# A change to a kernel

A Trainium2 kernel in Tile. Each change is traced through the code before it is run; then its result is given, and at the end why.

## The inputs

From the reference program:

~~~python
D_MODEL = 2048
BATCH = 1
SEQ = 256
DEPTH = 1
DEC_BATCH = 8
DEC_SEQ = 1
PAST_LEN = 2048
PAGE_SIZE = 128
D_MIX = D_MODEL
D_GROUP = D_MIX // 4
RWKV_D = D_GROUP
RWKV_HD = 64
RWKV_H = RWKV_D // RWKV_HD
RWKV_R_DECAY = 96
RWKV_R_A = 96
RWKV_R_GATE = 256
RWKV_PROJ = 3 * RWKV_D + RWKV_R_DECAY + RWKV_R_A + RWKV_R_GATE
RWKV_SPLITS = (RWKV_D, 2 * RWKV_D, 3 * RWKV_D, 3 * RWKV_D + RWKV_R_DECAY, 3 * RWKV_D + RWKV_R_DECAY + RWKV_R_A)
RWKV_LN_EPS = 64e-5
S5_D = D_GROUP
S5_CH = 16
S5_G = S5_D // S5_CH
S5_N = 64
GDN_D = D_GROUP
GDN_HD = 128
GDN_H = GDN_D // GDN_HD
GDN_CONV = 4
GDN_CHUNK = 64
GDN_PROJ = 4 * GDN_D + 2 * GDN_H
LRU_D = D_MIX - RWKV_D - S5_D - GDN_D
LRU_BLOCKS = 8
LRU_BS = LRU_D // LRU_BLOCKS
LRU_CONV = 4
LRU_C = 8.0
LRU_PROJ = 2 * LRU_D
IN_SPLITS = (RWKV_PROJ, RWKV_PROJ + S5_D, RWKV_PROJ + S5_D + GDN_PROJ)
N_IN = RWKV_PROJ + S5_D + GDN_PROJ + LRU_PROJ
D_FF = 5632
FFN_CONV = 3
NORM_EPS = 1e-6
F32 = jnp.float32
~~~

The reference program's inputs, by name, type and shape:

~~~text
x_prompt: float32 [1, 256, 2048]
x_sample: float32 [8, 1, 2048]
c_prompt: float32 [1, 2048]
c_sample: float32 [8, 2048]
state_rwkv_wkv: float32 [1, 8, 8, 64, 64]
state_rwkv_shift: float32 [1, 8, 1984]
state_s5_re: float32 [1, 8, 32, 64]
state_s5_im: float32 [1, 8, 32, 64]
state_gdn: float32 [1, 8, 4, 128, 128]
state_gdn_conv: float32 [1, 8, 3, 1536]
state_lru_h: float32 [1, 8, 512]
state_lru_conv: float32 [1, 8, 3, 512]
state_ffn_conv: float32 [1, 8, 2, 11264]
ada_w: float32 [1, 2048, 12288]
ada_b: float32 [1, 12288]
norm1_g: float32 [1, 2048]
norm2_g: float32 [1, 2048]
final_g: float32 [2048]
w_in: float32 [1, 2048, 5576]
w_out: float32 [1, 2048, 2048]
rwkv_mu: float32 [1, 1984]
rwkv_w0: float32 [1, 512]
rwkv_w_up: float32 [1, 96, 512]
rwkv_a0: float32 [1, 512]
rwkv_a_up: float32 [1, 96, 512]
rwkv_g_up: float32 [1, 256, 512]
rwkv_k_k: float32 [1, 512]
rwkv_k_a: float32 [1, 512]
rwkv_r_k: float32 [1, 8, 64]
rwkv_ln_w: float32 [1, 512]
rwkv_ln_b: float32 [1, 512]
s5_lambda_re: float32 [1, 32, 64]
s5_lambda_im: float32 [1, 32, 64]
s5_log_dt: float32 [1, 32]
s5_b_re: float32 [1, 32, 64, 16]
s5_b_im: float32 [1, 32, 64, 16]
s5_c_re: float32 [1, 32, 16, 64]
s5_c_im: float32 [1, 32, 16, 64]
s5_d: float32 [1, 512]
s5_glu_w: float32 [1, 512, 512]
s5_glu_b: float32 [1, 512]
gdn_conv_w: float32 [1, 4, 1536]
gdn_a_log: float32 [1, 4]
gdn_dt_bias: float32 [1, 4]
gdn_norm_w: float32 [1, 128]
lru_conv_w: float32 [1, 4, 512]
lru_conv_b: float32 [1, 512]
lru_wr: float32 [1, 8, 64, 64]
lru_br: float32 [1, 512]
lru_wi: float32 [1, 8, 64, 64]
lru_bi: float32 [1, 512]
lru_lambda: float32 [1, 512]
ffn_w_up: float32 [1, 2048, 11264]
ffn_conv_w: float32 [1, 3, 11264]
ffn_conv_b: float32 [1, 11264]
ffn_w_down: float32 [1, 5632, 2048]
~~~

## The kernel

This version passes the check below. Parts that the changes do not touch are left out, as marked.

~~~python
import math
from itertools import chain
from contextlib import ExitStack
import numpy as np
import concourse.bass as bass
import concourse.tile as tile
from concourse import mybir
F32 = mybir.dt.float32
F32R = mybir.dt.float32r
I32 = mybir.dt.int32
AF = mybir.ActivationFunctionType
OP = mybir.AluOpType
PSUM = bass.MemoryType.PSUM
D = 2048
LP = 256
NB = 8
NT = LP + NB
P = 128
KT = D // P
DFF = 5632
FT = DFF // P
UNIT = 8
SLOT = 4 * NT
CH = 128
LOG2E = 1.4426950408889634
MAGIC = 12582912.0
TWO_PI = 2.0 * math.pi
EXP_H = math.exp(-0.5)
def _fm(v):
    v = np.asarray(v)
    return v.reshape(-1, P).T
def _two_pi_parts():
    c1 = np.float32(6.28125)
    c2 = np.float32(np.float64(TWO_PI) - np.float64(c1))
    c2 = np.float32(np.round(float(c2) * 2.0 ** 21) / 2.0 ** 21)
    c3 = np.float32(TWO_PI - float(c1) - float(c2))
    return float(c1), float(c2), float(c3)
def _constants():
    s = np.arange(P)[:, None]
    t = np.arange(P)[None, :]
    one = np.float32
# ... lines 42 to 53 left out
    vals = [1e-6, 1e-12, 64e-5, math.pi / 2, math.log(128.0 ** -0.5), 0.0]
    parts["val"] = np.broadcast_to(np.array(vals, dtype=one)[None, :], (P, len(vals)))
    return parts
def _where(parts):
    at, n = {}, 0
    for k, v in parts.items():
        at[k] = (n, v.shape[1])
        n += v.shape[1]
    return at, n
_IN_BLOCKS = 44
_IN_ORDER = list(range(44))
def _in_columns():
    cols = []
    base_s5 = 1984
    base_gdn = base_s5 + 512
    base_lru = base_gdn + 2056
    for i in range(4):
        cols.append(list(range(base_s5 + i * P, base_s5 + (i + 1) * P)))
    for i in range(8):
        cols.append(list(range(base_lru + i * P, base_lru + (i + 1) * P)))
    cols.append(list(range(1536, 1632)) + [-1] * 32)
    cols.append(list(range(1632, 1728)) + list(range(base_gdn + 2048, base_gdn + 2056)) + [-1] * 24)
    for i in range(2):
        cols.append(list(range(1728 + i * P, 1728 + (i + 1) * P)))
    for first in (512, 0, 1024):
        for i in range(4):
            cols.append(list(range(first + i * P, first + (i + 1) * P)))
    for first in (512, 0, 1024, 1536):
        for i in range(4):
            cols.append(list(range(base_gdn + first + i * P, base_gdn + first + (i + 1) * P)))
    return cols
def _pick(m, cols):
    idx = np.array(cols)
    out = np.zeros(m.shape[:-1] + (len(cols),), m.dtype)
    ok = idx >= 0
    out[..., ok] = m[..., idx[ok]]
    return out
def _rwkv_cols():
    cols = _in_columns()
    return [[c if c < 1984 else -1 for c in cols[n]] for n in range(12, 28)]
def _params(i):
    g = {k: np.asarray(v) for k, v in i.items()}
    rw = np.stack([_pick(g["rwkv_mu"][0], c) for c in _rwkv_cols()], 1)
    out = {
        "n1": _fm(g["norm1_g"][0]), "n2": _fm(g["norm2_g"][0]), "nf": _fm(g["final_g"]),
# ... lines 99 to 104 left out
        "s5d": np.tile(g["s5_d"][0].reshape(16, 32).T, (4, 1)),
# ... lines 106 to 108 left out
        "galog": np.broadcast_to(np.tile(g["gdn_a_log"][0], 3)[None, :], (P, 12)),
        "gdtb": np.broadcast_to(np.tile(g["gdn_dt_bias"][0], 3)[None, :], (P, 12)),
# ... lines 111 to 115 left out
def _ffn_params(i):
    g = {k: np.asarray(v) for k, v in i.items()}
    out = {
        "fcw": np.concatenate([_fm(_ff_cols(g["ffn_conv_w"][0][k])) for k in range(3)], 1),
        "fcb": _fm(_ff_cols(g["ffn_conv_b"][0])),
    }
    return out
def _ada_cols(m):
    t = m.reshape(m.shape[:-1] + (6, KT, P))
    first = []
    for j in range(8):
        first += [t[..., 0, 2 * j, :], t[..., 0, 2 * j + 1, :], t[..., 1, 2 * j, :], t[..., 1, 2 * j + 1, :]]
    rest = [t[..., s, k, :] for s in (2, 3, 4, 5) for k in range(KT)]
    return np.concatenate(first + rest, -1)
def _gdn_cols(v):
    return np.concatenate([v[..., 512:1024], v[..., 0:512], v[..., 1024:1536]], -1)
def _ff_cols(v):
    t = v.reshape(v.shape[:-1] + (2, FT, P))
    t = np.moveaxis(t, -3, -2)
    return t.reshape(v.shape)
def _stream(blocks):
    n = blocks.shape[0]
    pad = -n % UNIT
    if pad:
        blocks = np.concatenate([blocks, np.zeros((pad, P, P), blocks.dtype)], 0)
    b = blocks.reshape(-1, UNIT, P, P)
    return np.ascontiguousarray(b.transpose(0, 2, 1, 3)).reshape(-1, P, UNIT * P)
def _layout(inputs):
    i = {k: np.asarray(v) for k, v in inputs.items()}
# ... lines 145 to 151 left out
    cT = np.zeros((P, KT, 32), c.dtype)
    cT[:, :, :9] = c.T.reshape(KT, P, 9).transpose(1, 0, 2)
    a["c"] = cT
    aw = _ada_cols(i["ada_w"][0]).reshape(D, 96, 4, 32)
    early = aw[:, :32].reshape(8, 2, P, 8, 4, 4, 32).transpose(3, 0, 2, 1, 5, 4, 6)
    late = aw[:, 32:].reshape(KT, P, 4, 16, 2, 2, 32).transpose(2, 0, 4, 1, 5, 3, 6)
    a["ada"] = np.concatenate([early.reshape(64, P, 1024), late.reshape(128, P, 1024)], 0)
    w = np.concatenate([_pick(i["w_in"][0], col) for col in _in_columns()], 1)
    w = w.reshape(KT, P, _IN_BLOCKS, P)
    first = w[:, :, :4].transpose(0, 2, 1, 3).reshape(-1, P, P)
    rest = w[:, :, _IN_ORDER[4:]].transpose(2, 0, 1, 3).reshape(-1, P, P)
    a["win"] = _stream(np.concatenate([first, rest], 0))
    wo = i["w_out"][0].reshape(4, 4, P, KT, P)[[1, 3, 0, 2]].reshape(16, P, KT, P)
    wa = wo[:12].transpose(2, 0, 1, 3).reshape(-1, P, P)
    wb = wo[12:].transpose(2, 0, 1, 3).reshape(-1, P, P)
    a["wout"] = _stream(np.concatenate([wa, wb], 0))
    up = _ff_cols(i["ffn_w_up"][0]).reshape(KT, P, 2 * FT, P)
    a["wup"] = _stream(up.transpose(2, 0, 1, 3).reshape(-1, P, P))
    dn = i["ffn_w_down"][0].reshape(FT, P, KT, P)
    a["wdn"] = _stream(dn.transpose(2, 0, 1, 3).reshape(-1, P, P))
# ... lines 172 to 179 left out
    a["glu"] = np.ascontiguousarray(i["s5_glu_w"][0].reshape(4, P, 512).transpose(1, 0, 2))
    h0 = np.stack([i["state_s5_re"][0], i["state_s5_im"][0]], 0)
    a["s5h0"] = np.ascontiguousarray(h0.reshape(2, NB, 16, P).transpose(3, 0, 2, 1))
    lw = z(P, 2, 4, P)
# ... lines 184 to 195 left out
    sh = i["state_rwkv_shift"][0]
    a["rsh0"] = np.ascontiguousarray(np.stack([_pick(sh, col).T for col in _rwkv_cols()], 1))
    st = i["state_rwkv_wkv"][0].reshape(NB, 4, 2, 64, 64)
    a["rwst"] = np.ascontiguousarray(st.transpose(2, 3, 1, 0, 4).reshape(P, 4, NB, 64))
# ... lines 200 to 205 left out
_OUT_SHAPES = {
# ... lines 207 to 216 left out
def _unlayout(o):
# ... lines 218 to 229 left out
    def ungdn(v):
        return np.concatenate([v[..., 512:1024], v[..., 0:512], v[..., 1024:]], -1)
# ... lines 232 to 236 left out
    def unff(v):
        t = v.reshape(v.shape[:-1] + (FT, 2, P))
        return np.moveaxis(t, -2, -3).reshape(v.shape)
    fc = unff(o["o_fc"].transpose(2, 1, 0).reshape(10, 2 * DFF))
    fcp = fc[None, None, :2]
    fcs = np.stack([unff(o["o_fcs"].transpose(2, 1, 0).reshape(NB, 2 * DFF)), fc[2:]], 1)[None]
    c = np.ascontiguousarray
    return tuple(c(v) for v in (
        yp, ys,
        rw, rsh[None, :1], s5[0][None, :1], s5[1][None, :1], gd, gcp, lh[None, :1], lc, fcp,
        rws, rsh[None, 1:], s5[0][None, 1:], s5[1][None, 1:], gds, gcs, lh[None, 1:], lcs, fcs))
_SMALL = ((32, "ks", 16), (96, "km", 7), (288, "kl", 6))
TABLES = (0, 0, 1, 1, 2, 2, 3, 3, 3)
WEAVE = 4
PART, WP, HL, NA = 4, 6, 3, 12
FILL_TRI = {"r": (10, 9, 6, 6, 6), "g": (10, 6, 6, 6, 6)}
QUEUES = ('sync',) * 6
FILL_R = (2, 4, 4)
FILL_G = (8, 6)
FIRST = 4
WU = 5
TE = {32: ((0, 0), (0, 0), (0, 0)), 64: ((0,), (0,), (0,))}
POOL_PAIRS = (3, 6)
HF2 = 3
FILL_O = (6, 3)
class _Kernel:
    def __init__(self, ctx, tc, a):
        self.ctx, self.tc, self.a = ctx, tc, a
        nc = self.nc = tc.nc
        self.V, self.S, self.T, self.G = nc.vector, nc.scalar, nc.tensor, nc.gpsimd
        self.const = ctx.enter_context(tc.tile_pool(name="const", bufs=1))
        self.acc = ctx.enter_context(tc.tile_pool(name="acc", bufs=4, space=PSUM))
        self.adaps = ctx.enter_context(tc.tile_pool(name="adaps", bufs=1, space=PSUM))
        self.mxps = ctx.enter_context(tc.tile_pool(name="mxps", bufs=3, space=PSUM))
        self.wp = ctx.enter_context(tc.tile_pool(name="wp", bufs=WP))
        self.hp = ctx.enter_context(tc.tile_pool(name="hl", bufs=HL))
        self.small = ctx.enter_context(tc.tile_pool(name="small", bufs=2))
        self.filler = iter(())
    def constants(self):
        nc, a = self.nc, self.a
        parts = _constants()
        at, n = _where(parts)
        cst = self.const.tile([P, n], F32, name="cst")
        nc.sync.dma_start(cst, a["cst"])
        self.c = {k: cst[:, o:o + w] for k, (o, w) in at.items()}
        at, n = _PRM
        prm = self.const.tile([P, n], F32, name="prm")
# ... lines 284 to 286 left out
        ones = self.const.tile([P, P], F32, name="ones")
        self.V.memset(ones, 1.0)
        self.ones = ones
    def A(self, name, *dims, pool=None):
        n = int(np.prod(dims))
        pool = pool or self.ap
        t = pool.tile([P, SLOT], F32, name=name, tag=pool.name)
        return _shape(t[:, :n], dims)
    def B(self, *dims):
        t = self.trp.tile([P, 16 * P], F32, name="big")
        return _shape(t[:, :int(np.prod(dims))], dims)
    def mx(self, name, *dims):
        t = self.mxps.tile([P, 512], F32, name=name, tag="mx")
        n = int(np.prod(dims))
        return _shape(t[:, :n], dims)
    def sm(self, name, *dims):
        n = int(np.prod(dims))
        w, tag, bufs = [c for c in _SMALL if n <= c[0]][0]
        t = self.keep.tile([P, w], F32, name=name, tag=tag, bufs=bufs)
        return _shape(t[:, :n], dims)
    def packed(self, name, *shapes):
        sizes = [int(np.prod(d)) for d in shapes]
        t = self.sm(name, sum(sizes))
        at = np.cumsum([0] + sizes)
        return [_shape(t[:, at[j]:at[j + 1]], d) for j, d in enumerate(shapes)]
    def blk(self, name, n):
        return self.hf.tile([P, 2 * NT + 2], F32, name=name, tag="hf")[:, :n]
    def mul(self, o, x, y):
        self.V.tensor_tensor(o, x, y, op=OP.mult)
    def add(self, o, x, y):
        self.V.tensor_tensor(o, x, y, op=OP.add)
    def sub(self, o, x, y):
        self.V.tensor_tensor(o, x, y, op=OP.subtract)
    def stt(self, o, x, s, y, op0=OP.mult, op1=OP.add):
        self.V.scalar_tensor_tensor(o, x, s, y, op0=op0, op1=op1)
    def ts(self, o, x, s1, s2=None, op0=OP.mult, op1=None):
        if op1 is None:
            self.V.tensor_scalar(o, x, s1, None, op0=op0)
        else:
            self.V.tensor_scalar(o, x, s1, s2, op0=op0, op1=op1)
    def act(self, o, x, f, bias=0.0, scale=1.0):
        return self.S.activation(o, x, f, bias=bias, scale=scale)
    def copy(self, o, x):
        self.S.copy(o, x)
    def cmul(self, ore, oim, xre, xim, yre, yim, t1, t2, pool=None):
        e, t3, t4 = (self.G, *pool) if pool else (self.V, t1, t2)
        self.mul(t1, xre, yre)
        self.mul(t2, xim, yim)
        self.sub(ore, t1, t2)
        e.tensor_tensor(t3, xre, yim, op=OP.mult)
        e.tensor_tensor(t4, xim, yre, op=OP.mult)
        e.tensor_tensor(oim, t3, t4, op=OP.add)
    def exp_exact(self, o, x, n, t):
        k, r, q, e = t("k", n), t("r", n), t("q", n), t("e", n)
        self.ts(r, x, -87.0, 88.0, op0=OP.max, op1=OP.min)
        self.ts(k, r, LOG2E, MAGIC, op0=OP.mult, op1=OP.add)
        self.ts(k, k, MAGIC, op0=OP.subtract)
        self.stt(r, k, -0.693359375, r)
        self.stt(r, k, 2.12194440e-4, r)
        self.ts(q, r, 1.0 / 5040.0)
        for c in (1.0 / 720.0, 1.0 / 120.0, 1.0 / 24.0, 1.0 / 6.0, 0.5, 1.0):
            self.stt(q, q, c, r, op0=OP.add, op1=OP.mult)
        self.ts(e.bitcast(I32), k, 127.0, 8388608.0, op0=OP.add, op1=OP.mult)
        self.stt(o, q, 1.0, e, op0=OP.add, op1=OP.mult)
    def log1p_small(self, o, x, t1, t2):
        self.ts(t1, x, 2.0, op0=OP.add)
        self.V.reciprocal(t2, t1)
        self.mul(t1, x, t2)
        self.mul(t2, t1, t1)
        self.ts(o, t2, 1.0 / 15.0)
        for c in (1.0 / 13.0, 1.0 / 11.0, 1.0 / 9.0, 1.0 / 7.0, 1.0 / 5.0, 1.0 / 3.0):
            self.stt(o, o, c, t2, op0=OP.add, op1=OP.mult)
        self.stt(o, o, 1.0, t1, op0=OP.add, op1=OP.mult)
        self.ts(o, o, 2.0)
    def softplus(self, o, y, t1, t2, t3):
        self.act(t1, y, AF.Abs)
        self.act(t3, t1, AF.Exp, scale=-1.0)
        self.log1p_small(o, t3, t1, t2)
        self.stt(o, y, 0.0, o, op0=OP.max, op1=OP.add)
    def reduce_2pi(self, o, x, k, near=None):
        c1, c2, c3 = _two_pi_parts()
        self.ts(k, x if near is None else near, 1.0 / TWO_PI, MAGIC, op0=OP.mult, op1=OP.add)
        self.ts(k, k, MAGIC, op0=OP.subtract)
        self.stt(o, k, -c1, x)
        self.stt(o, k, -c2, o)
        self.stt(o, k, -c3, o)
    def sincos(self, s, c, r, t):
        pi = 3.1415925
        self.ts(t, r, -pi, pi, op0=OP.max, op1=OP.min)
        self.act(s, t, AF.Sin)
        self.act(t, t, AF.Abs)
        self.act(c, t, AF.Sin, bias=self.eps["hpi"], scale=-1.0)
    def s5_tables(self):
        nc, p = self.nc, self.p
        scratch = self.A("s5t", SLOT)
        used = [0]
        def t(name, n):
            used[0] += n
            return scratch[:, used[0] - n:used[0]]
# ... lines 386 to 448 left out
        for h in range(2):
# ... lines 450 to 453 left out
            for tau in range(4):
                if tau == 3:
                    for ri in range(2):
                        self.V.tensor_copy(ab[ri][:, :, 3, :], bb[:, ri, qs])
                else:
                    self.cmul(ab[0][:, :, tau], ab[1][:, :, tau], bb[:, 0, qs], bb[:, 1, qs],
                              b8(3 - tau, 0), b8(3 - tau, 1), u5, u6, (u7, u8))
            for ri in range(2):
                for g in range(2):
                    ps = self.mx("wbps", 4, P)
                    for j in range(4):
                        self.T.transpose(ps[:, j], ab[ri][:, 4 * g + j].rearrange("p t c -> p (t c)"),
                                         self.c["ident"])
                    self.copy(self.s5wb[ri][:, 8 * h + 4 * g:8 * h + 4 * g + 4], ps)
                    yield
        ca = [self.A(f"ca{h}", 8, 4, 32) for h in range(2)]
# ... lines 470 to 508 left out
    def s5(self):
        nc, p = self.nc, self.p
        U = self.A("s5u", 4, NT, pool=self.xp)
# ... lines 512 to 518 left out
        Z = self.A("s5z", 4, NT, pool=self.xp)
        Zp = Z[:, :, :LP].rearrange("p n (j t) -> p n j t", t=4)
        for h in range(2):
# ... lines 522 to 559 left out
            HS = [self.A(f"hs{ri}", 8, 73) for ri in range(2)]
# ... lines 561 to 593 left out
    def lru(self):
        nc, p = self.nc, self.p
        sp, l1, l2, l3, l4, neg, pos, dbl = self.packed("lrus", *[(4,)] * 8)
        self.ts(l4, p["lam"], -1.0)
        self.softplus(sp, l4, l1, l2, l3)
        self.ts(neg, sp, -8.0)
        self.ts(pos, sp, 8.0)
        self.ts(dbl, sp, -16.0)
        cv0 = self.sm("lcv0", 4, 3, NB)
        nc.gpsimd.dma_start(cv0, self.a["lruc0"])
        h0 = self.sm("lh0", 4, NB)
        nc.gpsimd.dma_start(h0, self.a["lruh0"])
        w = self.A("lw", 2, 4, P)
        nc.gpsimd.dma_start(w, self.a["lruw"])
        cw = p["lcw"].rearrange("p (k n) -> p k n", n=4)
        pre, pt = self.sm("lpre", 4, NB), self.sm("lpt", 4, NB)
        self.conv_state(pre, pt, cv0, cw, 3, 4)
        raw = self.sm("lraw", 4, 11)
        xc = self.A("lxc", 4, NT, pool=self.xp)
        for n in range(4):
            ps = self.proj(4 + n)
            self.conv(xc[:, n], ps, [cw[:, k, n:n + 1] for k in range(4)], p["lcb"][:, n:n + 1])
            self.copy(raw[:, n], ps[:, LP - 3:])
        self.add(xc[:, :, LP:], xc[:, :, LP:], pre)
        self.conv_out(raw, cv0, "o_lc", "o_lcs", 3, 4, "lcso")
        gate = self.A("lgate", 4, NT, pool=self.xp)
        for n in range(4):
            self.act(gate[:, n], self.proj(8 + n), AF.Gelu_apprx_tanh)
        r, ig = self.A("lr", 4, NT, pool=self.xp), self.A("lig", 4, NT, pool=self.xp)
        for k, (o, b) in enumerate(((r, "lbr"), (ig, "lbi"))):
            for n in range(4):
                ps = self.mx("lps", NT)
                self.T.matmul(ps, w[:, k, n], xc[:, n], start=True, stop=True)
                self.act(o[:, n], ps, AF.Sigmoid, bias=p[b][:, n:n + 1])
        self.mul(ig, ig, xc)
        a, th, e2 = self.A("la", 4, NT), self.A("lth", 4, NT), xc
        for n in range(4):
            s = lambda v: v[:, n:n + 1]
            self.act(a[:, n], r[:, n], AF.Exp, scale=s(neg))
            self.act(th[:, n], r[:, n], AF.Tanh, scale=s(pos))
            self.act(e2[:, n], r[:, n], AF.Exp, scale=s(dbl))
        self.stt(th, e2, 1.0, th, op0=OP.add, op1=OP.mult)
        self.act(th, th, AF.Sqrt)
        self.mul(ig, ig, th)
        self.mul(pre, a[:, :, LP:], h0)
        self.add(ig[:, :, LP:], ig[:, :, LP:], pre)
        self.V.memset(a[:, :, LP:], 0.0)
        self.V.memset(a[:, :, 0:1], 0.0)
        flat = lambda v: v.rearrange("p a b -> p (a b)")
        self.V.tensor_tensor_scan(flat(r), flat(a), flat(ig), 0.0, op0=OP.mult, op1=OP.add)
        lh = self.sm("lh", 4, 9)
        self.V.tensor_copy(lh, r[:, :, LP - 1:])
        nc.gpsimd.dma_start(self.a["o_lh"], lh)
        Y = self.A("ly", 4, NT)
        self.mul(Y, r, gate)
        return Y
    def conv(self, o, ps, w, b=None):
        K = len(w)
        if b is None:
            self.S.mul(o, ps, w[K - 1])
        else:
            self.act(o, ps, AF.Identity, bias=b, scale=w[K - 1])
        for k in range(K - 2, -1, -1):
            d = K - 1 - k
            self.stt(o[:, d:LP], ps[:, 0:LP - d], w[k], o[:, d:LP])
    def conv_state(self, pre, t, st, w, K, n):
        for k in range(K):
            wk = w[:, k, :, None].to_broadcast([P, n, NB])
            if k == 0:
                self.mul(pre, st[:, :, 0], wk)
            else:
                self.mul(t, st[:, :, k], wk)
                self.add(pre, pre, t)
    def conv_out(self, raw, st, op, os, K, n, name):
        nc = self.nc
        nc.gpsimd.dma_start(self.a[op], raw[:, :, 0:K])
        so = self.sm(name, n, K, NB)
        self.V.tensor_copy(so[:, :, 0:K - 1], st[:, :, 1:K])
        self.V.tensor_copy(so[:, :, K - 1], raw[:, :, K:])
        nc.gpsimd.dma_start(self.a[os], so)
    def shifted(self, n, o):
        return self.drain(self.shifted_steps(n, o))
    def shifted_steps(self, n, o):
        ps = yield from self.proj_steps(n)
        j = n - 12
        both = self.blk("raw", 2 * NT + 1)
        raw, d = both[:, :1 + NT], both[:, 1 + NT:]
        self.V.memset(raw[:, 0:1], 0.0)
        self.copy(raw[:, 1:], ps)
        self.V.tensor_copy(self.rsho[:, j], raw[:, LP:])
        self.sub(d[:, :LP], raw[:, 0:LP], raw[:, 1:LP + 1])
        self.sub(d[:, LP:], self.rsh0[:, j], raw[:, LP + 1:])
        self.stt(o, d, self.p["mu"][:, j:j + 1], raw[:, 1:])
        return raw
    def rsqrt(self, o, ps, bias, ebias=0.0, scale=1.0):
        self.act(o, ps, AF.Ln, bias=bias, scale=scale)
        self.act(o, o, AF.Exp, scale=-0.5, bias=ebias)
    def rwkv_in(self):
# ... lines 692 to 724 left out
        mid, pm, im, end, oka, sc = self.packed("rsm", *[(4, 2)] * 4, (4,), (4,))
# ... lines 726 to 731 left out
        EP = [EPt[:, 4 * h:4 * h + 4] for h in range(2)]
        EM = self.A("rem", 4, 2, CH)
# ... lines 734 to 761 left out
        AR = [self.A(f"rar{h}", 4, 2 * CH) for h in range(2)]
# ... lines 763 to 772 left out
    def rwkv_rv(self, d):
        nc, p = self.nc, self.p
        AR, arv, epv, Kt, Bt, k, kk, aa, ws, end = (
            d[x] for x in ("AR", "arv", "epv", "Kt", "Bt", "k", "kk", "aa", "ws", "end"))
# ... lines 777 to 808 left out
        Y = self.A("ry", 4, NT)
        nc.gpsimd.memset(Y[:, :, LP:], 0.0)
        d.update(Y=Y, tok=tok, s=s, bon=bon)
    def transposed(self, X, XT, ms):
        for u in range(ms.start, ms.stop, 4):
            v = slice(u, u + 4)
            self.V.transpose(X[:, v].rearrange("p m t -> p (m t)"), XT[:, v].rearrange("p m t -> p (m t)"))
    def tri_inverse(self, LT, X, XT, M, nm):
# ... lines 817 to 819 left out
        dy = self.zp.tile([P, 512], F32, name="z")
        D, Y = (_shape(dy[:, 256 * j:256 * j + 256], (16, 16)) for j in range(2))
        pr = _shape(self.zp.tile([P, 384], F32, name="mat", bufs=3)[:, :256], (16, 16))
        out = self.dram.tile([8, M, 16, 16], F32, name=nm + "dl")
        back = self.dram.tile([8, M, 16, 16], F32, name=nm + "dx")
        Q = [getattr(nc, e) for e in QUEUES]
# ... lines 826 to 847 left out
        G = M // 2
# ... lines 849 to 852 left out
        for u in range(0, M, G):
            z = _shape(self.zp.tile([P, 8 * P], F32, name="tz", bufs=2)[:, :G * P], (G, P))
# ... lines 855 to 869 left out
        for w in (32, 64):
            at = [(slice(b, b + w), slice(b + w, b + 2 * w)) for b in range(0, P, 2 * w)]
            zs = []
            for u in range(0, M, G):
                z = _shape(self.zp.tile([P, 8 * P], F32, name="tz", bufs=2)[:, :G * w], (G, w))
# ... lines 875 to 901 left out
    def minus(self, o, x, e, s=-1.0):
        if e:
            self.act(o, x, AF.Copy, scale=s)
        else:
            self.ts(o, x, s)
    def rwkv_tri(self, d):
        AR, Bt = d["AR"], d["Bt"]
        LT, X, XT = (self.B(16, P) for j in range(3))
# ... lines 910 to 921 left out
    def rwkv_core(self, d):
        nc, p = self.nc, self.p
        AR, Kt, Bt, tok, end, pm, XT = (d[x] for x in ("AR", "Kt", "Bt", "tok", "end", "pm", "XT"))
        Y = d["Y"]
        S1 = _shape(self.zp.tile([P, 512], F32, name="state", bufs=1), (4, P))
# ... lines 927 to 929 left out
        for c in range(2):
            for n in range(4):
# ... lines 932 to 934 left out
                for e in range(2):
# ... lines 936 to 940 left out
                    m = self.zp.tile([P, 384], F32, name="mat", bufs=3)
# ... lines 942 to 953 left out
                rhs = self.zp.tile([P, P], F32, name="rhs", bufs=3)
# ... lines 955 to 960 left out
                un = self.zp.tile([P, P], F32, name="un", bufs=3)
# ... lines 962 to 986 left out
    def rows(self, *xs):
        t = _shape(self.zp.tile([P, P], F32, name="rowin", tag="rhs", bufs=3), (4, 4, 8))
        if len(xs) < 4:
            self.V.memset(t, 0.0)
        for j, x in enumerate(xs):
            self.V.tensor_copy(t[:, :, j], x)
        ps = self.mx("rowps", P)
        self.T.transpose(ps, t.rearrange("p a b c -> p (a b c)"), self.c["ident"])
        return ps
    def rows_in(self, *xs):
        o = self.zp.tile([P, P], F32, name="rowk", tag="un", bufs=3)
        self.copy(o, self.rows(*xs))
        return o
    def rows_split(self, x, j):
        ps = self.rows(x, x, x)
        hi, o = (self.zp.tile([P, P], F32R, name="rowk", tag="un", bufs=3) for _ in range(2))
        self.copy(hi, ps)
        self.stt(o, hi.bitcast(F32), self.c["low"][:, j:j + 1], ps)
        return o
    def rows_apart(self, rows, dtype=F32):
        o = _shape(self.ap.tile([P, SLOT], dtype, name="rowv", tag="A")[:, :NB * P], (NB, P))
        eq = self.c["eq8"][:, :, None].to_broadcast([P, NB, P])
        self.mul(o, rows.bitcast(F32)[:, None, :].to_broadcast([P, NB, P]), eq)
        return o
    def vectors(self):
        t = _shape(self.zp.tile([P, 8 * P], F32, name="tz", bufs=2), (4, NB, 32))
        self.G.memset(t, 0.0)
        flat = t.rearrange("p n b c -> p n (b c)")
        return t, lambda j: flat[:, :, 8 * j:8 * j + 33 * NB - 32:33]
    def state_products(self, name, v, states, w):
        ps = self.mx(name, w)
        for b in range(NB):
            for n in range(4):
                rows = slice(32 * n, 32 * n + 32)
                self.T.matmul(ps[rows], v[:, n, b], states[n][:, b], start=b == 0, stop=b == NB - 1,
                              tile_position=(0, 32 * n))
        o = self.zp.tile([P, P], F32, name="prod", tag="un", bufs=3)[:, :w]
        self.copy(o, ps)
        return o
    def rwkv_samples(self, d, Y):
# ... lines 1027 to 1058 left out
        KB = self.rows_in(s["k"], nb)
        yield
        VS = self.rows_apart(self.rows(s["v"], sa))
# ... lines 1062 to 1094 left out
    def gdn_state(self):
# ... lines 1096 to 1104 left out
        for j, (o, w) in enumerate(((0, P), (P, P), (2 * P, NB))):
            self.T.transpose(ps[:w, j], self.ab[96:104, o:o + w], self.c["ident"][96:104, 96:104])
            self.copy(gt[:w, j], ps[:w, j])
        y, sp, be, t1, t2, t3, ea, g = self.packed("gsm", *[(3, 4)] * 8)
        gc, tail, gend, nbe = self.packed("gsm2", (2, 4), (2, 4), (4,), (4,))
# ... lines 1110 to 1116 left out
        self.T.matmul(ps, self.c["incl"], g[:, 0:2], start=True, stop=True)
        self.copy(gc, ps)
        ps = self.mx("gtot", 2, 4)
        self.T.matmul(ps, self.ones, g[:, 0:2], start=True, stop=True)
# ... lines 1121 to 1129 left out
        self.act(egs, ps[:, 0], AF.Exp)
        self.copy(bes, ps[:, 1])
        return dict(cv0=cv0, pre=pre, cw=cw, g=g, gc=gc, tail=tail, be=be, gend=gend, nbe=nbe, egs=egs, bes=bes)
    def gdn_blocks(self, d):
        cv0, pre, cw = (d[k] for k in ("cv0", "pre", "cw"))
        raw = self.sm("graw", 12, 11)
        for j, nm in enumerate("kqv"):
            x = self.A("g" + nm, 4, NT, pool=self.xp)
            for n in range(4):
                m = 4 * j + n
                ps = yield from self.proj_steps(28 + m)
                self.conv(x[:, n], ps, [cw[:, k, m:m + 1] for k in range(4)])
                self.copy(raw[:, m], ps[:, LP - 3:])
            self.add(x[:, :, LP:], x[:, :, LP:], pre[:, 4 * j:4 * j + 4])
            self.act(x, x, AF.Silu)
# ... lines 1145 to 1150 left out
    def gdn_norm(self, x, b):
        sq = self.A("gsq", 4, NT)
        self.act(sq, x, AF.Square)
        for n in range(4):
            ps = self.mx("gnps", NT)
            self.T.matmul(ps, self.ones, sq[:, n], start=True, stop=True)
            self.act(sq[:, n], ps, AF.Ln, bias=self.eps["n"])
        self.act(sq, sq, AF.Exp, scale=-0.5, bias=b)
        self.mul(x, x, sq)
    def gdn_k(self, d):
# ... lines 1161 to 1164 left out
        EG = d["EG"] = self.A("geg", 2, 4, CH)
        DTt = self.A("gdt", 8, CH)
        DT = d["DT"] = [DTt[:, 4 * c:4 * c + 4] for c in range(2)]
# ... lines 1168 to 1177 left out
        LT, X, XT = both[:, 0], both[:, 1], self.B(8, P)
        strict4 = self.c["strict"][:, None, :].to_broadcast([P, 4, P])
        for c in range(2):
# ... lines 1181 to 1183 left out
            L = LT[:, 4 * c:4 * c + 4]
# ... lines 1185 to 1188 left out
            bm = _shape(self.zp.tile([P, 512], F32, name="z"), (4, P))
# ... lines 1190 to 1193 left out
    def gdn_qv(self, d):
# ... lines 1195 to 1203 left out
        AT = d["AT"] = [ATt[:, 4 * c:4 * c + 4] for c in range(2)]
# ... lines 1205 to 1223 left out
        self.ts(nbe, be[:, 1], -1.0)
        d.update(ktok=ktok, vtok=vtok, kg=kg, qg=qg, end=gend)
    def gdn_core(self, d):
        nc = self.nc
        XT, AT, ktok, vtok = d["XT"], d["AT"], d["ktok"], d["vtok"]
        Y = self.A("gy", 4, NT)
        S = _shape(self.zp.tile([P, 512], F32, name="state", bufs=1), (4, P))
        for c in range(2):
# ... lines 1232 to 1242 left out
            vn = self.zp.tile([P, 512], F32, name="z")
            vn = _shape(vn, (4, P))
            self.copy(vn, ps)
            self.fill(FILL_G[0])
            po = self.mx("gops", 4, P)
            for h in range(4):
                self.T.matmul(po[:, h], vn[:, h], AT[c][:, h], start=True, stop=not c)
                if c:
                    self.T.matmul(po[:, h], S[:, h], d["qg"][:, h], start=False, stop=True)
            self.copy(Y[:, :, CH * c:CH * c + CH], po)
            ps = self.mx("gsps", 4, P)
            for h in range(4):
                self.T.matmul(ps[:, h], ktok[:, c, h], vn[:, h], start=True, stop=True)
            if c == 0:
                self.copy(S, ps)
            else:
                for h in range(4):
                    self.stt(S[:, h], S[:, h], d["end"][:, h:h + 1], ps[:, h])
        nc.gpsimd.dma_start(self.a["o_gd"], S)
        return Y
# ... lines 1263 to 1313 left out
    def stream(self, name):
        unit = None
        for i in range(self.a[name].shape[0]):
            w = self.wp.tile([P, UNIT * P], F32, name="w")
            self.nc.sync.dma_start(w, self.a[name][i])
            for u in range(0, UNIT, PART):
                hi = self.hp.tile([P, PART * P], F32R, name="whi")
                lo = self.hp.tile([P, PART * P], F32R, name="wlo")
                v = w[:, u * P:(u + PART) * P]
                with self.tc.high_priority():
                    self.copy(hi, v)
                    self.sub(lo, v, hi.bitcast(F32))
                for j in range(PART):
                    c = slice(j * P, j * P + P)
                    yield hi[:, c], lo[:, c]
    def split(self, hi, lo, x):
        self.copy(hi, x)
        self.sub(lo, x, hi.bitcast(F32))
    def mm3(self, ps, w, x, start, stop):
        self.T.matmul(ps, w[0], x[0], start=start, stop=False)
        self.T.matmul(ps, w[0], x[1], start=False, stop=False)
        self.T.matmul(ps, w[1], x[0], start=False, stop=stop)
    def hl(self):
        h = self.hh.tile([P, KT * NT], F32R, name="xhi")
        l = self.hh.tile([P, KT * NT], F32R, name="xlo")
        return _shape(h, (KT, NT)), _shape(l, (KT, NT))
    def proj(self, n):
        if n < 4:
            return self.first[n]
        return self.drain(self.proj_steps(n))
    def proj_steps(self, n):
        ps = self.acc.tile([P, 512], F32, name=f"acc_p{n}", tag="acc")[:, :NT]
        for k in range(KT):
            self.mm3(ps, next(self.win), (self.h[0][:, k], self.h[1][:, k]), k == 0, k == KT - 1)
            yield
        for _ in range(self.ada_after.get(n, 0)):
            self.ada(1)
            yield
        return ps
    @staticmethod
    def drain(gen):
        while True:
            try:
                next(gen)
            except StopIteration as e:
                return e.value
    @staticmethod
    def weave(a, b, n):
        done = object()
        while True:
            some = False
            for g in [a] * n + [b]:
                if next(g, done) is not done:
                    some = True
                    yield
            if not some:
                return
    def fill(self, n):
        for _ in range(n):
            next(self.filler, None)
    def ada_steps(self):
        for j in range(8):
            ps = self.adaps.tile([P, 512], F32, name="adaps")[:, :P]
# ... lines 1377 to 1386 left out
            self.ada_end(ps, self.zp.tile([P, P], F32, name="part", bufs=1), slice(4 * j, 4 * j + 4))
            yield
        for j in range(4):
            ps = self.adaps.tile([P, 512], F32, name="adaps")
# ... lines 1391 to 1401 left out
    def ada_unit(self, n):
        w = self.wp.tile([P, UNIT * P], F32, name="w")
        self.nc.sync.dma_start(w, self.a["ada"][n])
        return w
    def ada_end(self, ps, part, at):
        n = at.stop - at.start
        self.V.transpose(part, ps)
        bias = self.p["adab"][:, at, None].to_broadcast([P, n, 9])
        self.add(self.mod[:, at], _shape(part, (n, 32))[:, :, 0:9], bias)
    def ada(self, n):
        for _ in range(n):
            next(self.ada_gen, None)
    def norm_stat(self, ps):
        r = self.const.tile([P, NT], F32, name="rstd")
        self.act(r, ps, AF.Ln, bias=self.eps["n"], scale=1.0 / D)
        self.act(r, r, AF.Exp, scale=-0.5)
        return r
    def modulated(self, j, rstd, am, sh, e, direct):
        x = self.x[j // 2][:, 2 * (j % 2):2 * (j % 2) + 2]
        at = slice(2 * j, 2 * j + 2)
        hi, lo = self.h[0][:, at], self.h[1][:, at]
        hf = _shape(self.blk("hf", 2 * NT), (2, NT))
        e.tensor_tensor(hf, x, rstd[:, None, :].to_broadcast([P, 2, NT]), op=OP.mult)
        self.mul(hf[:, :, LP:], hf[:, :, LP:], am[:, :, 1:])
        self.add(hf[:, :, LP:], hf[:, :, LP:], sh[:, :, 1:])
        if direct:
            self.V.tensor_copy(hi[:, :, LP:], hf[:, :, LP:])
        for o in (hi, hf) if direct else (hf,):
            for u in range(2):
                self.act(o[:, u, :LP], hf[:, u, :LP], AF.Identity, bias=sh[:, u, 0:1], scale=am[:, u, 0:1])
        if not direct:
            self.copy(hi, hf)
        for u in (slice(0, 1), slice(1, 2)) if direct else (slice(0, 2),):
            self.sub(lo[:, u], hf[:, u], hi[:, u].bitcast(F32))
    def scales(self, am, sc, g):
        self.stt(am, sc, 1.0, g[:, :, None].to_broadcast([P, g.shape[1], 9]), op0=OP.add, op1=OP.mult)
    def sum_squares(self):
        ps = self.mx("ssq", NT)
        for i in range(4):
            sq = self.A("sq", 4, NT)
            self.act(sq, self.x[i], AF.Square)
            for u in range(4):
                self.T.matmul(ps, self.ones, sq[:, u], start=i + u == 0, stop=i + u == 6)
        return ps
    def start(self):
        nc = self.nc
        cT = self.zp.tile([P, KT * 32], F32, name="z")
        nc.sync.dma_start(cT, self.a["c"])
        self.constants()
        cs = self.const.tile([P, KT * 32], F32, name="cs")
        self.act(cs, cT, AF.Silu)
        self.cs = _shape(cs, (KT, 32))
        mod = self.const.tile([P, 96 * 9], F32, name="mod")
        self.mod = _shape(mod, (96, 9))
        self.ada_gen = self.ada_steps()
        self.x = [self.A("x", 4, NT, pool=self.xp) for i in range(4)]
        for i in range(4):
            nc.gpsimd.dma_start(self.x[i], self.a["x"][:, 4 * i:4 * i + 4])
        self.win = self.stream("win")
        self.ada(WU)
        blocks = [next(self.win) for _ in range(UNIT)]
        self.ada(8 - WU)
        rstd = self.norm_stat(self.sum_squares())
        self.h = self.hl()
        self.first = [self.acc.tile([P, 512], F32, name="acc", tag="acc")[:, :NT] for n in range(4)]
        tables = self.s5_tables()
        for j in range(9):
            ready, blocks = blocks, ()
            for u in range(8):
                if u == WU and 0 < j < 8:
                    blocks = [next(self.win) for _ in range(UNIT)]
                if 0 < j < 8:
                    self.ada(1)
                if j:
                    k, n = 2 * j - 2 + u // 4, u % 4
                    self.mm3(self.first[n], ready[u], (self.h[0][:, k], self.h[1][:, k]), k == 0, k == KT - 1)
                for _ in range(TABLES[j]):
                    next(tables, None)
            if j == 0:
                blocks = ready
            if j < 8:
                m = self.mod[:, 4 * j:4 * j + 4]
                am = _shape(self.small.tile([P, 18], F32, name="am"), (2, 9))
                self.scales(am, m[:, 2:4], self.p["n1"][:, 2 * j:2 * j + 2])
                self.modulated(j, rstd, am, m[:, 0:2], self.G, True)
        self.drain(tables)
    def mixers(self):
        ys = [self.s5(), self.lru()]
        r = self.rwkv_in()
        g = self.gdn_state()
        rv, gb = self.rwkv_rv(r), self.gdn_blocks(g)
        self.filler = chain(rv, gb)
        self.rwkv_tri(r)
        self.drain(rv)
        Y = self.rwkv_core(r)
        ys.append(Y)
        while "k" not in g:
            next(gb)
        tail = self.weave(gb, chain(self.rwkv_samples(r, Y), self.rwkv_out(r, Y)), WEAVE)
        self.filler = chain(tail, self.out_first(ys))
        self.gdn_k(g)
        self.drain(tail)
        self.gdn_qv(g)
        Y = self.gdn_core(g)
        self.gdn_samples(g, Y)
        self.gdn_out(g, Y)
        self.split(self.y[0][:, 12:], self.y[1][:, 12:], Y)
        self.drain(self.filler)
    def out_first(self, ys):
        nc = self.nc
        self.y = self.hl()
        self.wo = self.stream("wout")
        self.x = [self.A("x", 4, NT, pool=self.xp) for i in range(4)]
        for i in range(3):
            at = slice(4 * i, 4 * i + 4)
            self.split(self.y[0][:, at], self.y[1][:, at], ys[i])
            yield
        for n in range(KT):
# ... lines 1520 to 1522 left out
            self.gated(x, x0, ps, self.mod[:, 32 + n])
            self.ada(1)
            yield
    def out_steps(self, ks):
        ps = self.acc.tile([P, 512], F32, name="acc", tag="acc")[:, :NT]
        for k in ks:
            self.mm3(ps, next(self.wo), (self.y[0][:, k], self.y[1][:, k]), k == ks[0], k == ks[-1])
            yield
        return ps
    def out_last(self):
        for n in range(KT):
            x = self.x[n // 4][:, n % 4]
            ps = self.drain(self.out_steps(range(12, 16)))
            self.gated(x, x, ps, self.mod[:, 32 + n])
            self.square_in(x, n)
            self.unnormed(x, n)
    def unnormed(self, x, n):
        hi, lo = self.xa[0][:, n], self.xa[1][:, n]
        am = self.am2[:, n]
        self.act(hi[:, :LP], x[:, :LP], AF.Copy, scale=am[:, 0:1])
        self.stt(lo[:, :LP], x[:, :LP], am[:, 0:1], hi[:, :LP].bitcast(F32), op0=OP.mult, op1=OP.subtract)
        t = self.small.tile([P, NB], F32, name="xas")
        self.G.tensor_tensor(t, x[:, LP:], am[:, 1:], op=OP.mult)
        self.G.tensor_copy(hi[:, LP:NT], t)
        self.G.tensor_tensor(lo[:, LP:NT], t, hi[:, LP:NT].bitcast(F32), op=OP.subtract)
    def gated(self, o, x, ps, g):
        self.stt(o[:, :LP], ps[:, :LP], g[:, 0:1], x[:, :LP])
        t = self.small.tile([P, NB], F32, name="gts")
        self.mul(t, ps[:, LP:], g[:, 1:])
        self.add(o[:, LP:], t, x[:, LP:])
    def square_in(self, x, n):
        sq = self.blk("sqx", NT)
        self.act(sq, x, AF.Square)
        if n == 0:
            self.ss = self.ssp.tile([P, NT], F32, name="ss")
            self.G.tensor_copy(self.ss, sq)
        elif n < KT - 1:
            self.G.tensor_tensor(self.ss, self.ss, sq, op=OP.add)
        self.last_sq = sq
    def total(self):
        ps = self.mx("ssq", NT)
        self.T.matmul(ps, self.ones, self.ss, start=True, stop=False)
        self.T.matmul(ps, self.ones, self.last_sq, start=False, stop=True)
        return ps
    def ffn_state(self):
        nc = self.nc
        cw = self.p["fcw"].rearrange("p (k n) -> p k n", n=88)
        for k, t in enumerate(self.fpre):
            self.G.tensor_tensor(t, t, cw[:, k, :, None].to_broadcast([P, 88, NB]), op=OP.mult)
        self.G.tensor_tensor(self.fpre[0], self.fpre[0], self.fpre[1], op=OP.add)
    def ffn_tiles(self):
        self.act_parts = [self.ffp.tile([P, FT * NT], F32R, name=n) for n in ("ahi", "alo")]
        self.xa = [_shape(t[:, (FT - 17) * NT:(FT - 17) * NT + KT * (NT + 10)], (KT, NT + 10)) for t in self.act_parts]
        self.am2 = _shape(self.ffp.tile([P, KT * 9], F32, name="am2"), (KT, 9))
        self.scales(self.am2, self.mod[:, 64:80], self.p["n2"])
        sh = _shape(self.ffp.tile([P, KT * 10], F32, name="sh2"), (KT, 10))
        self.G.tensor_copy(sh[:, :, 0:9], self.mod[:, 48:64])
        self.G.memset(sh[:, :, 9:], 0.0)
        hi, lo = (t[:, :, NT:] for t in self.xa)
        self.G.tensor_copy(hi, sh)
        self.G.tensor_tensor(lo, sh, hi.bitcast(F32), op=OP.subtract)
    def ffn(self):
# ... lines 1585 to 1589 left out
        raw = _shape(self.ffp.tile([P, 880], F32, name="fraw"), (88, 10))
        cw = self.p["fcw"].rearrange("p (k n) -> p k n", n=88)
        def block(pair, w):
            ps = self.acc.tile([P, 512], F32, name="acc", tag="acc")[:, :w]
            for k in range(KT):
                self.mm3(ps, next(up), (pair[0][:, k], pair[1][:, k]), k == 0, k == KT - 1)
            return ps
        first = [block(self.xa, NT + 10) for m in range(FIRST)]
        for j in range(8):
            t = slice(2 * j, 2 * j + 2)
            self.modulated(j, rstd, self.am2[:, t], self.mod[:, 48:64][:, t], self.V, False)
        for f in range(FT):
            gv = _shape(self.blk("gv", 2 * NT), (2, NT))
            for u in range(2):
                m = 2 * f + u
                if m < FIRST:
                    sh = self.small.tile([P, 9], F32, name="sh")
                    self.copy(sh, first[m][:, NT:NT + 9])
                    ps = self.blk("up", NT)
                    self.mul(ps, first[m][:, :NT], rstd)
                    self.act(ps[:, :LP], ps[:, :LP], AF.Identity, bias=sh[:, 0:1])
                    self.add(ps[:, LP:], ps[:, LP:], sh[:, 1:])
                else:
                    ps = block(self.h, NT)
                self.copy(raw[:, m], ps[:, LP - 2:])
                self.conv(gv[:, u], ps, [cw[:, k, m:m + 1] for k in range(3)], self.p["fcb"][:, m:m + 1])
            self.add(gv[:, :, LP:], gv[:, :, LP:], self.fpre[0][:, 2 * f:2 * f + 2])
            silu = self.act(gv[:, 0], gv[:, 0], AF.Silu)
            self.mul(gv[:, 1], gv[:, 0], gv[:, 1])
            self.split(ahi[:, f], alo[:, f], gv[:, 1])
            self.ada(1)
        nc.gpsimd.dma_start(self.a["o_fc"], raw)
        eps = self.small.tile([P, 1], F32, name="eps")
# ... lines 1623 to 1625 left out
        for n in range(KT):
            x = self.x[n // 4][:, n % 4]
            ps = self.acc.tile([P, 512], F32, name="acc", tag="acc")[:, :NT]
            for k in range(FT):
                self.mm3(ps, next(dn), (ahi[:, k], alo[:, k]), k == 0, k == FT - 1)
            self.gated(x, x, ps, self.mod[:, 80 + n])
            self.square_in(x, n)
            if n // 2 in POOL_PAIRS:
                self.act(x, x, AF.Copy, scale=self.p["nf"][:, n:n + 1])
        r = self.const.tile([P, NT], F32, name="rstd")
        self.act(r, self.total(), AF.Sqrt, bias=eps, scale=1.0 / D)
        self.V.reciprocal(r, r)
        for j in range(8):
            x = self.x[j // 2][:, 2 * (j % 2):2 * (j % 2) + 2]
            if j in POOL_PAIRS:
                self.G.tensor_tensor(x, x, r[:, None, :].to_broadcast([P, 2, NT]), op=OP.mult)
            else:
                for u in range(2):
                    self.stt(x[:, u], x[:, u], self.p["nf"][:, 2 * j + u:2 * j + u + 1], r, op0=OP.mult, op1=OP.mult)
            (nc.scalar if j % 2 else nc.sync).dma_start(self.a["o_y"][:, 2 * j:2 * j + 2], x)
    def run(self):
        tc, ctx = self.tc, self.ctx
        pool = lambda c, name, bufs, **kw: c.enter_context(tc.tile_pool(name=name, bufs=bufs, **kw))
        self.hh = pool(ctx, "hh", 1)
        self.xp = pool(ctx, "X", 4)
        self.ssp = pool(ctx, "ss", 1)
        self.dram = pool(ctx, "dram", 1, space=bass.MemoryType.DRAM)
        self.ada_after = {n: 2 for n in range(4, 44)}
        with ExitStack() as c:
            self.hf = pool(c, "hf", 2)
            self.keep = pool(c, "keep", 1)
            self.zp = pool(c, "zp", 1)
            self.trp = pool(c, "trp", 3)
            self.ap = pool(c, "A", NA)
            self.start()
            self.mixers()
        prf = pool(ctx, "prf", 1).tile([P, 352], F32, name="prf")
# ... lines 1663 to 1666 left out
        self.fpre = [_shape(fpre.tile([P, 88 * NB], F32, name=f"fpre{k}"), (88, NB)) for k in range(2)]
# ... lines 1668 to 1676 left out
    def __init__(self, tiles):
        self.tiles = tiles
    def __getitem__(self, at):
        return self.tiles[at[1] // 8][:, at[1] % 8]
def _shape(t, dims):
    if len(dims) <= 1:
        return t
    names = "abcd"[:len(dims)]
    pat = "p (" + " ".join(names) + ") -> p " + " ".join(names)
    return t.rearrange(pat, **{names[j]: dims[j] for j in range(len(dims) - 1)})
_PRM_WIDTHS = [("n1", 16), ("n2", 16), ("nf", 16), ("adab", 96), ("mu", 16), ("w0", 4), ("a0", 4), ("kk", 4),
               ("ka", 4), ("rk", 4), ("lnw", 4), ("lnb", 4), ("s5lr", 16), ("s5li", 16), ("s5dt", 16),
               ("s5d", 16), ("glub", 4), ("gcw", 48), ("gnw", 1), ("galog", 12), ("gdtb", 12), ("lcw", 16),
               ("lcb", 4), ("lbr", 4), ("lbi", 4), ("lam", 4)]
def _prm_at():
    at, n = {}, 0
    for k, w in _PRM_WIDTHS:
        at[k] = (n, w)
        n += w
    return at, n
_PRM = _prm_at()
def kernel(**inputs):
# ... lines 1699 to 1703 left out
    for name, v in arrays.items():
        a[name] = nc.dram_tensor(name, v.shape, mybir.dt.from_np(v.dtype), kind="ExternalInput").ap()
    for name, shape in _OUT_SHAPES.items():
        a[name] = nc.dram_tensor(name, shape, F32, kind="ExternalOutput").ap()
# ... lines 1708 to 1713 left out
~~~

## The check

Each version is built for the chip and then run in the instruction-level simulator with its race detector on. The run must end, and the outputs must be finite and agree with the reference within bounds. A version can fail by a data race, a semaphore race, a deadlock, NaN or inf, wrong values, a read of memory that it has not written, or a refusal by the build. The simulator fills memory that was never written with NaN and refuses most reads of bytes that still belong to an earlier tile. Tile gives a tile its slot at its first write; tiles of one tag take their slots in the order in which the code first writes them, while other ready work may be reordered; a deadlock over slots is found when the kernel is built.

## Change 1, to the kernel above

~~~diff
--- before.py
+++ after.py
@@ -29,6 +29,15 @@
 def _fm(v):
     v = np.asarray(v)
     return v.reshape(-1, P).T
+def _wave():
+    late = [(k, n) for k in range(KT) for n in range(4, WAVE)]
+    order = [(k, n) for k in range(KT - 2) for n in range(4)]
+    at = 12 * (WAVE - 4)
+    order[8 * 6:] = [x for u in range(8) for x in order[48 + u:49 + u] + late[u * at // 8:(u + 1) * at // 8]]
+    order += late[at:at + 2 * (WAVE - 4)]
+    for k in (KT - 2, KT - 1):
+        order += [(k, n) for n in range(WAVE)]
+    return order
 def _two_pi_parts():
     c1 = np.float32(6.28125)
     c2 = np.float32(np.float64(TWO_PI) - np.float64(c1))
@@ -158,8 +167,8 @@
     a["ada"] = np.concatenate([early.reshape(64, P, 1024), late.reshape(128, P, 1024)], 0)
     w = np.concatenate([_pick(i["w_in"][0], col) for col in _in_columns()], 1)
     w = w.reshape(KT, P, _IN_BLOCKS, P)
-    first = w[:, :, :4].transpose(0, 2, 1, 3).reshape(-1, P, P)
-    rest = w[:, :, _IN_ORDER[4:]].transpose(2, 0, 1, 3).reshape(-1, P, P)
+    first = np.stack([w[k, :, _IN_ORDER[n]] for k, n in _wave()], 0)
+    rest = w[:, :, _IN_ORDER[WAVE:]].transpose(2, 0, 1, 3).reshape(-1, P, P)
     a["win"] = _stream(np.concatenate([first, rest], 0))
     wo = i["w_out"][0].reshape(4, 4, P, KT, P)[[1, 3, 0, 2]].reshape(16, P, KT, P)
     wa = wo[:12].transpose(2, 0, 1, 3).reshape(-1, P, P)
@@ -254,7 +263,7 @@
 FILL_R = (2, 4, 4)
 FILL_G = (8, 6)
 FIRST = 4
-WU = 5
+WAVE = 6
 TE = {32: ((0, 0), (0, 0), (0, 0)), 64: ((0,), (0,), (0,))}
 POOL_PAIRS = (3, 6)
 HF2 = 3
@@ -1338,7 +1347,7 @@
         l = self.hh.tile([P, KT * NT], F32R, name="xlo")
         return _shape(h, (KT, NT)), _shape(l, (KT, NT))
     def proj(self, n):
-        if n < 4:
+        if n < WAVE:
             return self.first[n]
         return self.drain(self.proj_steps(n))
     def proj_steps(self, n):
@@ -1458,33 +1467,34 @@
         for i in range(4):
             nc.gpsimd.dma_start(self.x[i], self.a["x"][:, 4 * i:4 * i + 4])
         self.win = self.stream("win")
-        self.ada(WU)
-        blocks = [next(self.win) for _ in range(UNIT)]
-        self.ada(8 - WU)
+        self.ada(8)
         rstd = self.norm_stat(self.sum_squares())
         self.h = self.hl()
         self.first = [self.acc.tile([P, 512], F32, name="acc", tag="acc")[:, :NT] for n in range(4)]
-        tables = self.s5_tables()
+        tables, order, at = self.s5_tables(), _wave(), 0
         for j in range(9):
-            ready, blocks = blocks, ()
+            if j == 7:
+                self.drain(tables)
+                self.first += [self.mx("accx", NT) for n in range(4, WAVE)]
             for u in range(8):
-                if u == WU and 0 < j < 8:
-                    blocks = [next(self.win) for _ in range(UNIT)]
                 if 0 < j < 8:
                     self.ada(1)
-                if j:
-                    k, n = 2 * j - 2 + u // 4, u % 4
-                    self.mm3(self.first[n], ready[u], (self.h[0][:, k], self.h[1][:, k]), k == 0, k == KT - 1)
+                end = 8 * j - 7 + u if j < 7 else 48 + (u + 1) * (1 + 12 * (WAVE - 4) // 8) if j < 8 else len(order)
+                while at < end:
+                    k, n = order[at]
+                    self.mm3(self.first[n], next(self.win), (self.h[0][:, k], self.h[1][:, k]), k == 0, k == KT - 1)
+                    at += 1
                 for _ in range(TABLES[j]):
                     next(tables, None)
-            if j == 0:
-                blocks = ready
             if j < 8:
                 m = self.mod[:, 4 * j:4 * j + 4]
                 am = _shape(self.small.tile([P, 18], F32, name="am"), (2, 9))
                 self.scales(am, m[:, 2:4], self.p["n1"][:, 2 * j:2 * j + 2])
                 self.modulated(j, rstd, am, m[:, 0:2], self.G, True)
-        self.drain(tables)
+        late = self.A("late", WAVE - 4, NT, pool=self.xp)
+        for n in range(4, WAVE):
+            self.copy(late[:, n - 4], self.first[n])
+            self.first[n] = late[:, n - 4]
     def mixers(self):
         ys = [self.s5(), self.lru()]
         r = self.rwkv_in()
~~~

### Trace

1. The hunks, in order.
- `_wave()`: new host order of (k, n) pairs, used for both layout and issue.
- `_layout`: `first` now follows `_wave()`, and `rest` starts at block 6 of `_IN_ORDER`.
- `WU = 5` becomes `WAVE = 6`.
- `proj`: blocks 4 and 5 also return `self.first[n]`.
- `start`: `ada(8)` at once and no block prefetch. Two PSUM tiles of tag `mx` are added at j == 7, where `tables` is drained. The matmul order is new, and a `late` tile in pool `X` receives copies of two accumulators.

2. `_wave` by hand. `order` begins with 14 * 4 = 56 pairs, and `at` = 24. The right side reads `order[48+u:49+u]` before the assignment and adds 3 late pairs for each u. That is 8 * 4 = 32, so the length is 80. `late[24:28]` gives k = 12, 13 for n = 4, 5, making 84. The last two k add 12, making 96 = 16 * 6. Each pair occurs once, with k rising for each n.

3. Does the host stream agree? `w[k, :, _IN_ORDER[n]]` is [P, P], stacked to 96 blocks, which is 12 units. `rest` has 38 * 16 = 608 blocks, which is 76 units. The total is 88 units with no padding, as before (64 + 640). The next block consumed after the wave is n = 6, in `lru`'s `proj(4 + n)` with n = 2. Stream order and consumption agree.

4. Are the `h` columns written before use?
- j = 0: `end` runs -7..0, so nothing is issued.
- j = 1: `end` runs 1..8, using k = 0, 1 from `modulated(0)`.
- j = 6: `end` reaches 48, using k up to 11 from `modulated(5)`.
- j = 7: the step is 1 + 24 // 8 = 4 and `end` runs 52..80, using k up to 13 from `modulated(6)`.
- j = 8: `end` = 96, using k = 14, 15 from `modulated(7)`.

Every k has been written by then. `start=k == 0` meets each n first, and `stop` meets it last.

5. PSUM. Could an open group share a bank? `acc` has 4 banks, `adaps` 1 and `mx` 3, which is 8 in all. The two `accx` tiles take two of the three `mx` slots from j = 7. `self.drain(tables)` stands before them, so the `wbps` tiles are already issued. `modulated` allocates no PSUM and ada uses `adaps`. One `mx` slot remains free and the copies release the two. The Trainium skill page on PSUM ties the has_written clear of a group's first matmul to one bank, and the six groups sit in six banks.

6. Does calling `next(tables, None)` after the drain at j = 7 and 8 break anything? An exhausted generator returns the default, so it does not.

7. Weight slots. `stream` and `ada_unit` share tag `w` with 6 slots. A stream unit's `w` tile is last read when its second part is split, at its fifth block, so at one block and one ada unit per u, its second half waits on only a few ada units. Those units are consumed by matmuls ahead in program order. `whi`/`wlo` need one part at a time with three slots. No cycle appears in the printed lines.

8. `late` in pool `X` (4 slots). The fifth tile needs a slot of `self.x`, whose last printed readers are the `modulated` calls, all before it. Then `s5u` and `s5z` take two, and `lxc` takes the fourth while `late` is still read. `lgate` can use a slot of `s5u` or `s5z` once it is released. The hidden middle of `s5` could hold more, but the printed tiles fit. `late` is 2 * 264 = 528 of 1056 columns, and only written columns are read. Its readers are `act` with a per-partition scale, `stt` and `copy`, all legal on fp32 SBUF, with inputs starting at partition 0.

9. What else ran inside `proj_steps(4)` and `proj_steps(5)`? Each ended with `for _ in range(self.ada_after.get(n, 0)): self.ada(1)`. `self.ada_after = {n: 2 for n in range(4, 44)}` is unchanged. With `if n < WAVE: return self.first[n]` those four ada steps vanish. `start` does not make up for them: its calls were 5 + 3 + 56 = 64, and they are still 8 + 56 = 64.

10. Are the four needed? The early part has 64 units, 8 for each of 8 j. `start` makes 64 calls, the first 8 completing `mod[:, 0:4]` before `scales`, so this fits one unit per yield. The late part has 128 units: `late` transposes to (4, KT, 2, ...), which is 32 units for each of four 16-block groups. The groups are `mod` 32:48, 48:64, 64:80 and 80:96.

11. Calls before the FFN in the passing code: 40 * 2 = 80 from the projections, plus 16 from `out_first`. That is 96 = 3 * 32, exactly enough to end group 64:80. The FFN then adds 44 calls, covering the last 32 before `self.mod[:, 80 + n]`. Now the first sum is 38 * 2 + 16 = 92. The third group would be left at 28 of 32 units, and its `ada_end` would not have been issued.

12. Who reads that group first? `ffn_tiles` has `self.scales(self.am2, self.mod[:, 64:80], self.p["n2"])`, and `unnormed` in `out_last` then reads `am2`. `out_last` has no ada call. Tile orders accesses by the traced sequence, so a write traced later cannot feed this read. `mod` is a `const` tile written only by `ada_end` in the printed lines, so columns 64:80 would hold bytes never written. The yields of the late loop (in `ada_steps`) and part of `run` are left out, so a coarser yield or an extra ada call there is not excluded. The 44 calls in `ffn` would have little purpose with a coarser yield.

13. Could the missing steps hurt elsewhere? `mod[:, 32 + n]` needs 32 late steps and gets 76 before `out_first`'s loop. `mod[:, 80 + n]` needs 128 and gets 92 + 44 = 136. Only 64:80 falls short.

14. Weighing. Wave order, `h` readiness, banks and the `late` slot close in the printed lines. The lost ada steps are left: four of an exact budget of 96. The forecast is that `scales` for `am2` reads `mod` columns nobody has written. That read comes first, and the NaN it would carry into `am2` and the FFN follows from it. The doubt lies in the unseen yield count and the unseen lines of `run`.

Verdict before the run: it reads memory that it has not written, or goes out of bounds (chance of passing: 27 in 100).

### Result

The version read memory that it had not written, or went out of bounds.

~~~text
RuntimeError: Attempt to read data for sbuf tensor mod_112 (id: 11) accessed memory that's uninitialized
~~~

## Trying a fix

Steps 9 to 12 found this. The message's `mod_112` is the tile `mod`; the message gives no columns, but `self.mod[:, 64:80]` ends at 92 of 96 late calls. A repair must supply the four calls that `proj_steps(4)` and `proj_steps(5)` made; the end of `start` restores them.

~~~diff
--- before.py
+++ after.py
@@ -1496,4 +1496,5 @@
             self.copy(late[:, n - 4], self.first[n])
             self.first[n] = late[:, n - 4]
+        self.ada(sum(self.ada_after[n] for n in range(4, WAVE)))
     def mixers(self):
         ys = [self.s5(), self.lru()]
~~~

The sum is 4, so 4 + 76 + 16 = 96 calls again precede `am2`, and from block 6 on every count equals the passing kernel's. The twelfth wave unit is used up by then, so the four ada units hold no half-read `w` slot hostage. Risk stays in what the first fault hid: the `late` tile in pool `X`, the two `accx` banks, and left-out lines of `s5` and `ada_steps`. These look sound in the printed lines. Chance of passing: 85 in 100.

The patched version passed the check.

The run confirms that four more ada calls before `am2` are enough; it was not run on a chip. The patch cures the fault: the generator again reaches the end of the third late group before `self.scales` reads it. The wave, the `accx` tiles and `late` all stay. What it gives up is the place of the four calls, which now stand together before `s5` instead of between the blocks of `lru`. By the count, four more calls in all in `self.ada_after` for blocks from 6 on would also do (not run); a larger count for block 4 or 5 alone would add none in the unpatched version, since `proj` returns before `proj_steps` for those.

## Why change 1 failed

The rule that decides the case is that a tile's columns hold data for a read only if their writer was traced before it. The writer here is the `ada_end` of each late group, and it is traced only as `self.ada(1)` advances the generator. Before the change, the two calls at the end of every `proj_steps` from block 4 on, with the 16 of `out_first`, came out exactly even, so the lines had no slack. The calls in `ffn` come after the read. By the code a chip would be harmed too (not run): `am2` would be formed from whatever bytes lay there.

The trace in hindsight. Step 9 decided it by noticing what else the early return drops, and steps 10 to 12 turned that into a count with a first reader. Recounted, the 64 calls in `start`, the 128 late units, 38 * 2 + 16 = 92, the 136 by the end of the FFN, the 96 wave pairs and the 88 stream units hold. The one-unit-per-yield count in steps 10 and 11 rested on left-out lines of `ada_steps`, and the number of projections in step 11 partly on callers of `proj_steps` that are left out. The two runs agree with it: 92 counted calls fail and 96 pass. They speak against the doubt in step 12, since a coarser yield or four unseen calls would have finished the group; fewer unseen calls are not excluded. The slot questions in steps 7 and 8 also rested partly on left-out lines; the patched version passes with the same `late` and `accx` code.

To carry over. When a change takes iterations out of a helper that also advances a background generator, recount the generator's calls up to each first read of what it produces, since the passing total may have no slack.
